# A change to a kernel

A Trainium2 kernel in Tile for eight cores. Each change is traced through the code before it is run; then its result is given, and at the end why.

## The inputs

From the reference program:

~~~python
D_MODEL = 1024
BATCH = 1
SEQ = 512
DEPTH = 1
N_MEM = 256
GRID_W = 64
EPS = 1e-6
ATT_HEADS = 8
ATT_KV_HEADS = 2
ATT_HEAD_DIM = 64
ATT_Q_DIM = ATT_HEADS * ATT_HEAD_DIM
ATT_KV_DIM = ATT_KV_HEADS * ATT_HEAD_DIM
ATT_BLOCK = 128
ROPE_THETA = 10000.0
ROPE_PAIRS_PER_AXIS = ATT_HEAD_DIM // 4
HG_HEADS = 4
HG_HEAD_K = 128
HG_HEAD_V = 128
HG_KEY_DIM = HG_HEADS * HG_HEAD_K
HG_VAL_DIM = HG_HEADS * HG_HEAD_V
HG_CHUNK = 32
MIX_WIDTH = ATT_Q_DIM + HG_VAL_DIM
IN_SPLITS = (ATT_Q_DIM, ATT_KV_DIM, ATT_KV_DIM, HG_KEY_DIM, HG_KEY_DIM, HG_KEY_DIM, HG_VAL_DIM, HG_VAL_DIM)
N_IN = ATT_Q_DIM + 2 * ATT_KV_DIM + 3 * HG_KEY_DIM + 2 * HG_VAL_DIM
X_HEADS = 4
X_HEAD_DIM = D_MODEL // X_HEADS
D_FF = 2816
CONV_W = 3
kernel_name = "hymba_axial_gqa_hgrn2_sandwich_convffn"
_drawn_inputs = setup_float32
def setup_float32(seed: int = 0) -> dict:
    key = jax.random.key(0)
    ks = jax.random.split(key, 22)
    f32 = jnp.float32
    L = DEPTH
    def nrm(k, shape, scale):
        return jax.random.normal(k, shape, f32) * scale
    def gain(k, shape):
        return 1.0 + nrm(k, shape, 0.05)
    return {
        "x": nrm(ks[0], (BATCH, SEQ, D_MODEL), 1.0),
        "mem": nrm(ks[1], (BATCH, N_MEM, D_MODEL), 1.0),
        "pre_mix_g": gain(ks[2], (L, D_MODEL)),
        "w_in": nrm(ks[3], (L, D_MODEL, N_IN), D_MODEL ** -0.5),
        "q_norm_g": gain(ks[4], (L, ATT_HEAD_DIM)),
        "k_norm_g": gain(ks[5], (L, ATT_HEAD_DIM)),
        "hg_lb": nrm(ks[6], (2, L + 1, HG_KEY_DIM), 0.5),
        "hg_out_norm_g": gain(ks[7], (L, HG_HEAD_V)),
        "w_out": nrm(ks[8], (L, MIX_WIDTH, D_MODEL), MIX_WIDTH ** -0.5),
        "post_mix_g": gain(ks[9], (L, D_MODEL)),
        "pre_x_g": gain(ks[10], (L, D_MODEL)),
        "mem_norm_g": gain(ks[11], (L, D_MODEL)),
        "w_xq": nrm(ks[12], (L, D_MODEL, D_MODEL), D_MODEL ** -0.5),
        "w_xkv": nrm(ks[13], (L, D_MODEL, 2 * D_MODEL), D_MODEL ** -0.5),
        "w_xo": nrm(ks[14], (L, D_MODEL, D_MODEL), D_MODEL ** -0.5),
        "post_x_g": gain(ks[15], (L, D_MODEL)),
        "pre_ffn_g": gain(ks[16], (L, D_MODEL)),
        "w_up": nrm(ks[17], (L, D_MODEL, 2 * D_FF), D_MODEL ** -0.5),
        "conv_w": nrm(ks[18], (L, CONV_W, 2 * D_FF), CONV_W ** -0.5),
        "conv_b": nrm(ks[19], (L, 2 * D_FF), 0.02),
        "w_down": nrm(ks[20], (L, D_FF, D_MODEL), D_FF ** -0.5),
        "post_ffn_g": gain(ks[21], (L, D_MODEL)),
    }
def setup_float32(seed=0):
    import zlib
    import numpy as np
    out = dict(_drawn_inputs(seed))
    spreads = {}
    factors = {'q_norm_g': 8.0, 'k_norm_g': 8.0, 'conv_b': 4.099, 'hg_lb': 2.879}
    for name, (base, spread) in spreads.items():
        noise = np.random.default_rng([zlib.crc32(name.encode()), seed]).standard_normal(out[name].shape)
        drawn = base * np.exp(spread * noise) if base else spread * noise
        out[name] = jnp.asarray(drawn.astype(out[name].dtype))
    for name, factor in factors.items():
        out[name] = (out[name] * factor).astype(out[name].dtype)
    return out
def setup_inputs():
    return {k: jnp.asarray(v).astype(jnp.bfloat16) for k, v in setup_float32(0).items()}
~~~

## The kernel

This version passes the check below.

~~~python
import numpy as np
import ml_dtypes
from concourse import mybir
import concourse.bass as bass
from concourse.kernels.custom_comms.mesh import tile_mesh_allgather_device, tile_mesh_alltoall_device
AF = mybir.ActivationFunctionType
ALU = mybir.AluOpType
AX = mybir.AxisListType
BF = mybir.dt.bfloat16
F32 = mybir.dt.float32
GROUPS = [list(range(8))]
EPS = 1e-6
LEVELS = (256, 128, 64, 32, 16, 8, 4, 2, 1)
def input_shard_spec():
    return {
        "mem": (None, "hbm", None),
        "w_xq": (None, None, ("core_a", "core_b")),
        "w_xo": (None, ("core_a", "core_b"), None),
        "hg_lb": (None, None, ("core_a", "core_b", "hbm")),
    }
def _constants():
    p = np.arange(128)
    ident = np.eye(128, dtype=np.float32)
    rot = np.zeros((128, 128), np.float32)
    for i in range(0, 128, 2):
        rot[i + 1, i] = -1.0
        rot[i, i + 1] = 1.0
    shift = np.zeros((128, 64), np.float32)
    shift[64 + np.arange(64), np.arange(64)] = 1.0
    bd = (p[:, None] // 64 == p[None, :] // 64).astype(np.float32) / 64.0
    pair = (p[:, None] % 64 == p[None, :] % 64).astype(np.float32)
    masks = []
    for b in (8, 4, 2, 1):
        same = p[:, None] // (2 * b) == p[None, :] // (2 * b)
        masks.append((same & (p[:, None] // b != p[None, :] // b)).astype(np.float32))
    masks.append(ident)
    cb = np.concatenate([ident, shift, bd] + masks, axis=1).astype(ml_dtypes.bfloat16)
    t = np.arange(512)
    inv = np.power(np.float32(10000.0), -np.arange(16, dtype=np.float32) / np.float32(16)).astype(np.float32)
    ang = np.concatenate([(t // 64)[:, None].astype(np.float32) * inv, (t % 64)[:, None].astype(np.float32) * inv], axis=1)
    rep = (p % 64) // 2
    cos = np.cos(ang)[:, rep].T.astype(np.float32)
    sin = np.sin(ang)[:, rep].T.astype(np.float32)
    parity = (p[:, None] // 64 == (np.arange(8)[None, :] % 2)).astype(np.float32)
    cf = np.concatenate([rot, pair, cos, sin, ident], axis=1).astype(np.float32)
    return cb, cf, parity
def kernel(tc, ins, outs):
    nc = tc.nc
    sy, ve, sc, gp, te = nc.sync, nc.vector, nc.scalar, nc.gpsimd, nc.tensor
    cb_np, cf_np, par_np = _constants()
    cb_d = nc.inline_tensor(cb_np, name="cb_const")
    cf_d = nc.inline_tensor(cf_np, name="cf_const")
    par_d = nc.inline_tensor(par_np, name="par_const")
    pid = sy.partition_id()
    pid_p = gp.partition_id()
    with tc.sbuf_pool(name="sb", bufs=1) as sb, tc.psum_pool(name="ps", bufs=1) as ps:
        sc.preload_act_table_set("natural_log_exp_and_others")
        def mm(name="mm"):
            return ps.tile([128, 512], F32, name=name, tag="mm", bufs=5)
        def trp(name="tr"):
            return ps.tile([128, 8, 128], BF, name=name, tag="tr", bufs=2)
        xx = sb.tile([128, 2, 4, 1024], BF, name="xx", tag="big16")
        xt, xs = xx[:, 0], xx[:, 1]
        xr = ins["x"][0].rearrange("(i p) d -> p i d", p=128)
        w_in = ins["w_in"][0].rearrange("(k p) n -> p k n", p=128)
        cb = sb.tile([128, cb_np.shape[1]], BF, name="cb")
        galA = sb.tile([8, 128], BF, name="galA")
        sy.dma_start(out=cb[:, 0:128], in_=cb_d[:, 0:128])
        sy.dma_start(out=xt[:, 0, :], in_=xr[:, 0, :])
        sy.dma_start(out=galA[:], in_=ins["pre_mix_g"][0].rearrange("(k p) -> k p", p=128))
        galB = sb.tile([2, 128], BF, name="galB")
        for d in range(2):
            sy.dma_start(out=galB[:, d * 64:d * 64 + 64], in_=ins["hg_lb"][d])
        for i in range(1, 4):
            sy.dma_start(out=xt[:, i, :], in_=xr[:, i, :])
        LR = sb.tile([128, 9, 2, 512], BF, name="LR", tag="LR")
        L, R = {}, {}
        for bi, b in enumerate(LEVELS):
            L[b] = LR[:, bi, 0]
            R[b] = LR[:, bi, 1]
        gall = sb.tile([44, 128], BF, name="gall")
        gp.memset(gall[:], 0.0)
        def after(op, dep, kind=mybir.DependencyClass.NoSync):
            tc.add_manual_dep(op.ins, dep.ins.name, mybir.DependencyInfo(kind, mybir.DependencyReason.DATA))
        def zero_level(bi, dep=None):
            op = gp.memset(LR[:, bi].rearrange("p a t -> p (a t)").bitcast(F32), 0.0)
            if dep is not None:
                after(op, dep)
        gp.dma_start(out=gall[33:34, 0:64], in_=ins["q_norm_g"][0:1, :])
        gp.dma_start(out=gall[33:34, 64:128], in_=ins["k_norm_g"][0:1, :])
        gp.dma_start(out=gall[32:33, :], in_=ins["hg_out_norm_g"][0:1, :])
        for i, nm in ((8, "mem_norm_g"), (16, "pre_x_g"), (36, "pre_ffn_g")):
            gall_op = gp.dma_start(out=gall[i:i + 8, :], in_=ins[nm][0].rearrange("(k p) -> k p", p=128))
        for bi in (8, 0, 1):
            zero_level(bi, gall_op)
        hw = sb.tile([128, 8192], BF, name="hw", tag="hw")
        xT = hw[:, 0:4096].rearrange("p (k t) -> p k t", k=8)
        Wa = hw[:, 4096:5632].rearrange("p (k t) -> p k t", k=8)
        Wv = hw[:, 5632:7168].rearrange("p (k t) -> p k t", k=8)
        Wc = hw[:, 7168:8192].rearrange("p (k t) -> p k t", k=8)
        sy.dma_start(out=Wa[:, :, 0:64], in_=w_in[:, :, bass.ds(pid * 64 + 1280, 64)])
        sy.dma_start(out=Wa[:, :, 64:128], in_=w_in[:, :, bass.ds(pid * 64 + 1792, 64)])
        sy.dma_start(out=Wc[:, :, 0:64], in_=w_in[:, :, bass.ds(pid * 64, 64)])
        sy.dma_start(out=Wc[:, :, 64:128], in_=w_in[:, :, bass.ds((pid // 4) * 64 + 512, 64)])
        sy.dma_start(out=Wa[:, :, 128:192], in_=w_in[:, :, bass.ds(pid * 64 + 768, 64)])
        sy.dma_start(out=Wv[:, :, 0:128], in_=w_in[:, :, bass.ds((pid // 2) * 128 + 2304, 128)])
        sy.dma_start(out=Wv[:, :, 128:192], in_=w_in[:, :, bass.ds((pid // 4) * 64 + 640, 64)])
        sy.dma_start(out=cb[:, 128:], in_=cb_d[:, 128:])
        cf = sb.tile([128, cf_np.shape[1]], F32, name="cf")
        sy.dma_start(out=cf[:], in_=cf_d[:])
        par = sb.tile([128, 1], F32, name="par")
        sy.dma_start(out=par[:], in_=par_d[:, bass.ds(pid, 1)])
        memt = sb.tile([128, 1024], BF, name="memt", tag="tb", bufs=3)
        sy.dma_start(out=memt[:], in_=ins["mem"][0])
        w_xkv = ins["w_xkv"][0].rearrange("(k p) n -> p k n", p=128)
        memw = sb.tile([128, 9216], BF, name="memw", tag="memw")
        wk = memw[:, 0:2048].rearrange("p (k n) -> p k n", k=8)
        wv = memw[:, 2048:4096].rearrange("p (k n) -> p k n", k=8)
        wq = memw[:, 4096:6144].rearrange("p (k n) -> p k n", k=8)
        wo = memw[:, 6144:8192].rearrange("p (k n) -> p k n", k=2)
        sy.dma_start(out=wq, in_=ins["w_xq"][0].rearrange("(k p) n -> p k n", p=128))
        sy.dma_start(out=wk, in_=w_xkv[:, :, bass.ds((pid // 2) * 256, 256)])
        sy.dma_start(out=wv, in_=w_xkv[:, :, bass.ds((pid // 2) * 256 + 1024, 256)])
        sy.dma_start(out=wo, in_=ins["w_xo"][0].rearrange("(k p) n -> p k n", p=128))
        whg = sb.tile([128, 8, 512], BF, name="whg", tag="whg")
        sy.dma_start(out=whg[:], in_=w_in[:, :, 2816:3328])
        wout = sb.tile([128, 8, 1024], BF, name="wout", tag="wout")
        w_out = ins["w_out"][0].rearrange("(k p) n -> p k n", p=128)
        for i in range(4):
            sy.dma_start(out=wout[:, 2 * i:2 * i + 2], in_=w_out[:, 2 * i:2 * i + 2])
        xown = sb.tile([128, 512], BF, name="xown")
        for h in range(2):
            sy.dma_start(out=xown[h * 64:h * 64 + 64, :], in_=ins["x"][0][bass.ds(pid * 64, 64), h * 512:h * 512 + 512])
        gb = sb.tile([128, 3, 512], BF, name="gb")
        for j, nm in enumerate(("post_mix_g", "post_x_g", "post_ffn_g")):
            for h in range(2):
                sy.dma_start(out=gb[h * 64:h * 64 + 64, j, :], in_=ins[nm][0:1, h * 512:h * 512 + 512].partition_broadcast(64))
        ident = cb[:, 0:128]
        shift = cb[:, 128:192]
        bd = cb[:, 192:320]
        masks = [cb[:, 320 + 128 * i:448 + 128 * i] for i in range(5)]
        rot = cf[:, 0:128]
        pair = cf[:, 128:256]
        cos = cf[:, 256:768]
        sin = cf[:, 768:1280]
        identf = cf[:, 1280:1408]
        ones = sb.tile([128, 512], BF, name="ones")
        ve.memset(ones[:], 1.0)
        o128 = sb.tile([128, 128], BF, name="o128")
        ve.memset(o128[:], 1.0 / 128.0)
        mhalf = sb.tile([128, 8], F32, name="mhalf")
        ve.memset(mhalf[:], -0.5)
        epst = sb.tile([128, 1], F32, name="epst")
        ve.memset(epst[:], EPS)
        E1 = sb.tile([128, 512], BF, name="E1")
        ve.memset(E1[:], 1.0)
        def tf(name):
            return sb.tile([128, 512], F32, name=name, tag="tf", bufs=6)
        order = tc.manual_schedule(engines={mybir.EngineType.PE, mybir.EngineType.Activation, mybir.EngineType.DVE})
        order.__enter__()
        ss = sb.tile([128, 4], F32, name="ss")
        mv = sb.tile([128, 4], F32, name="mv")
        rs = sb.tile([128, 4], F32, name="rs")
        rsb = sb.tile([128, 3, 4], BF, name="rsb")
        zp = mm("zp")
        for _ in range(5):
            te.matmul(zp[:], lhsT=ones[:, 0:128], rhs=ones[:], start=True, stop=True, skip_group_check=True)
        gpsA = ps.tile([128, 8], BF, name="gpsA", tag="tr", bufs=2)
        te.transpose(gpsA[:], galA[:], ident[0:8, 0:8])
        gtA = sb.tile([128, 8], F32, name="gtA")
        gtB = sb.tile([128, 8], BF, name="gtB")
        ve.tensor_copy(gtA[:], gpsA[:])
        ve.tensor_copy(gtB[:], gpsA[:])
        gpsB = ps.tile([128, 2], BF, name="gpsB", tag="mm", bufs=5)
        te.transpose(gpsB[:], galB[:], ident[0:2, 0:2])
        gtL = sb.tile([128, 2], F32, name="gtL")
        ve.tensor_copy(gtL[:], gpsB[:])
        lbm = sb.tile([128, 8], F32, name="lbm")
        ve.tensor_tensor(lbm[:, 0:1], gtL[:, 0:1], gtL[:, 1:2], ALU.max)
        ve.tensor_scalar(lbm[:, 1:3], gtL[:, 0:2], lbm[:, 0:1], None, ALU.subtract)
        def sq_x(i):
            junk = sb.tile([128, 1024], BF, name="junk", tag="tb", bufs=3)
            sc.activation(junk[:], xt[:, i, :], AF.Square, accum_out=ss[:, i:i + 1])
        def ev_x(i, tp):
            ve.tensor_copy(xT[:, :, i * 128:i * 128 + 128], tp[:])
        VA = sb.tile([128, 4, 192], BF, name="VA")
        vps = []
        def v_mm(i2):
            vp = mm("vp")
            for i1 in range(2):
                i = i2 * 2 + i1
                for k in range(8):
                    te.matmul(vp[:, i1 * 192:i1 * 192 + 192], lhsT=xT[:, k, i * 128:i * 128 + 128], rhs=Wv[:, k, :], start=k == 0, stop=k == 7)
            vps.append(vp)
        def v_ev(i):
            sc.mul(VA[:, i, :], vps[i // 2][:, (i % 2) * 192:(i % 2) * 192 + 192], rs[:, i:i + 1])
        V = VA[:, :, 0:128]
        AVd = sb.tile([128, 4, 2, 64], BF, name="AVd")
        Es, dfs = {}, {}
        EBIG = (256, 128, 64, 32)
        f, w = slice(0, 64), slice(64, 128)
        def lv_df(b, eng):
            n = 256 // b
            Dv = D[:].rearrange("p (n h b) -> p n h b", h=2, b=b)
            df = tf("df")
            dv = df[:].rearrange("p (n h b) -> p n h b", h=2, b=b)
            ref = Dv[:, :, 1, 0:1].to_broadcast([128, n, b])
            eng.tensor_tensor(dv[:, :, 0, :], ref, Dv[:, :, 0, :], ALU.subtract)
            dfs[b] = df
            return eng.tensor_tensor(dv[:, :, 1, :], Dv[:, :, 1, :], ref, ALU.subtract)
        def lv_exp(b, js=None):
            if b in EBIG:
                E = EE[:, EBIG.index(b)]
            else:
                E = sb.tile([128, 512], BF, name="E", tag="E", bufs=4)
            Es[b] = E
            if b >= 128:
                for j in (range(256 // b) if js is None else js):
                    m = j * 2 * b + b
                    c = m // 128 - 1
                    sc.activation(E[:, m - b:m], D[:, m - b:m], AF.Exp, bias=D[:, m:m + 1], scale=-1.0)
                    sc.activation(E[:, m:m + b], D[:, m:m + b], AF.Exp, bias=nD[:, c:c + 1], scale=1.0)
            else:
                sc.activation(E[:], dfs[b][:], AF.Exp)
        def lv_op(b, which, eng):
            def v(t):
                return t.rearrange("p (n h b) -> p n h b", h=2, b=b)
            E = E1 if b == 1 else Es[b]
            dst, src, part, half = {"Lf": (L, K, f, 0), "Lw": (L, K, w, 1), "Rf": (R, Q, f, 1), "Rw": (R, Q, w, 0)}[which]
            eng.tensor_tensor(v(dst[b])[part, :, half, :], v(E[:])[part, :, half, :], v(src[:])[part, :, half, :], ALU.mult)
        def lv_ops(b, pool=""):
            for which in ("Lf", "Lw", "Rf", "Rw"):
                lv_op(b, which, gp if which in pool.split() else ve)
        ops_ = ps.tile([128, 512], F32, name="ops", tag="acc", bufs=1)
        ams = {}
        send1 = sb.tile([128, 8, 64], BF, name="send1")
        zrow = send1[0:1].rearrange("p r j -> p (r j)")
        ve.memset(zrow, 0.0)
        def gram(b):
            gpz = mm("gpz")
            for i in range(4):
                s0 = i * 128
                te.matmul(gpz[:, s0:s0 + 128], lhsT=(L[b] if b else K)[:, s0:s0 + 128], rhs=(R[b] if b else Q)[:, s0:s0 + 128], start=True, stop=True)
            ams[b] = gpz
        def mask(b):
            Am = sb.tile([128, 4, 128], BF, name="Am", tag="Am", bufs=3)
            bi = (8, 4, 2, 1, 0).index(b)
            ve.tensor_tensor(Am[:], ams[b][:].rearrange("p (i t) -> p i t", i=4), masks[bi].unsqueeze(1).to_broadcast([128, 4, 128]), ALU.mult)
            ams[b] = Am
        def addv(b):
            for i in range(4):
                te.matmul(ops_[:, i * 128:i * 128 + 128], lhsT=V[:, i, :], rhs=ams[b][:, i, :], start=False, stop=False, skip_group_check=True)
        def warm(dst, n):
            for _ in range(n):
                te.matmul(dst[:], lhsT=ones[:, 0:128], rhs=ones[:], start=True, stop=True, skip_group_check=True)
        def fold(out, w, n, k0=0, k1=8):
            ve.tensor_tensor(out, w, gtB[:, k0:k1].unsqueeze(2).to_broadcast([128, k1 - k0, n]), ALU.mult)
        rbp = mm("rbp")
        for i in range(4):
            tp = trp()
            for k in range(8):
                te.transpose(tp[:, k, :], xt[:, i, k * 128:k * 128 + 128], ident)
            warm(zp, 1 if i < 3 else 5)
            sq_x(i)
            ev_x(i, tp)
            if i == 1:
                sc.activation(lbm[:, 3:5], lbm[:, 1:3], AF.Exp)
        fold(Wa[:, 0:2, 0:128], Wa[:, 0:2, 0:128], 128, 0, 2)
        ve.tensor_scalar(mv[:], ss[:], 1.0 / 1024, EPS, ALU.mult, ALU.add)
        sc.activation(rs[:], mv[:], AF.Ln)
        sc.activation(rs[:], rs[:], AF.Exp, scale=-0.5)
        fold(Wa[:, 2:5, 0:128], Wa[:, 2:5, 0:128], 128, 2, 5)
        fold(Wa[:, 5:8, 0:128], Wa[:, 5:8, 0:128], 128, 5, 8)
        ve.tensor_copy(rsb[:, 0, :], rs[:])
        ve.tensor_tensor(rsb[:, 1, :], rs[:], rsb[:, 0, :], ALU.subtract)
        ve.tensor_scalar(rsb[:, 2, :], mv[:], EPS, None, ALU.mult)
        rbc = sb.tile([128, 512], F32, name="rbc")
        Wp = sb.tile([128, 8, 128], F32, name="Wp", tag="A")
        Wh = sb.tile([128, 8, 128], BF, name="Wh")
        Wl = sb.tile([128, 8, 128], BF, name="Wl")
        for hf in range(2):
            h4 = slice(hf * 4, hf * 4 + 4)
            gp.tensor_tensor(Wp[:, h4], Wc[:, h4], gtA[:, h4].unsqueeze(2).to_broadcast([128, 4, 128]), ALU.mult)
        fold(Wh[:], Wc, 128)
        for hf in range(2):
            h4 = slice(hf * 4, hf * 4 + 4)
            wl_op = gp.tensor_tensor(Wl[:, h4], Wp[:, h4], Wh[:, h4], ALU.subtract)
        for bi in (5, 6, 7):
            zero_level(bi, wl_op)
        gps = ps.tile([128, 44], BF, name="gps", tag="tr", bufs=2)
        for k in range(8):
            te.matmul(zp[:], lhsT=Wa[:, k, 0:128], rhs=xT[:, k, :], start=k == 0, stop=k == 7)
            if k == 5:
                for i in range(4):
                    for a in range(2):
                        te.matmul(rbp[:, i * 128:i * 128 + 128], lhsT=rsb[:, a, i:i + 1].to_broadcast([128, 128]), rhs=ident, start=a == 0, stop=a == 1)
        sc.copy(rbc[:], rbp[:])
        cp = mm("cp")
        for k in range(8):
            te.matmul(cp[:], lhsT=Wh[:, k, :], rhs=xT[:, k, :], start=k == 0, stop=False)
        te.transpose(gps[:], gall[:], ident[0:44, 0:44])
        zr = tf("zr")
        ve.tensor_tensor(zr[:], zp[:], rbc[:], ALU.mult)
        ve.tensor_scalar(zr[:], zr[:], -40.0, None, ALU.max)
        ve.tensor_tensor(lbm[:, 5:6], lbm[:, 3:4], lbm[:, 4:5], ALU.add)
        ve.reciprocal(lbm[:, 5:6], lbm[:, 5:6])
        lb = sb.tile([128, 3], F32, name="lb")
        ve.tensor_tensor(lb[:, 0:1], lbm[:, 3:4], lbm[:, 5:6], ALU.mult)
        ve.tensor_tensor(lb[:, 1:2], lbm[:, 4:5], lbm[:, 5:6], ALU.mult)
        ve.tensor_scalar(lb[:, 0:1], lb[:, 0:1], 1e-18, None, ALU.max)
        ve.tensor_scalar(lb[:, 2:3], lb[:, 1:2], -1.0, None, ALU.mult)
        sc.activation(zr[:], zr[:], AF.Exp, scale=-1.0)
        sc.activation(zr[:], zr[:], AF.Ln, bias=1.0)
        gt = sb.tile([128, 44], F32, name="gt")
        fold(Wa[:, :, 128:192], Wa[:, :, 128:192], 64)
        ve.tensor_copy(gt[:], gps[:])
        for k in range(8):
            te.matmul(cp[:], lhsT=Wl[:, k, :], rhs=xT[:, k, :], start=False, stop=k == 7)
        qp = mm("qp")
        def qp_mm(k0, k1):
            for k in range(k0, k1):
                te.matmul(qp[0:64], lhsT=Wa[:, k, 128:192], rhs=xT[:, k, :], start=k == 0, stop=k == 7)
                te.matmul(qp[64:128], lhsT=Wa[:, k, 128:192], rhs=xT[:, k, :], start=k == 0, stop=k == 7)
        qp_mm(0, 4)
        sg = tf("sg")
        sc.activation(sg[:], zr[:], AF.Exp, scale=-1.0)
        X = tf("X")
        ve.memset(X[64:128, 0:1], 0.0)
        sc.activation(X[0:64, :], sg[0:64, :], AF.Ln, bias=lb[0:64, 0:1], scale=lb[0:64, 1:2])
        sc.activation(X[64:128, 1:512], sg[64:128, 0:511], AF.Ln, bias=lb[64:128, 0:1], scale=lb[64:128, 1:2])
        K = sb.tile([128, 512], BF, name="K")
        Q = sb.tile([128, 512], BF, name="Q")
        ve.tensor_scalar(K[:], sg[:], lb[:, 2:3], lb[:, 1:2], ALU.mult, ALU.add)
        fold(Wv[:, 0:4], Wv[:, 0:4], 192, 0, 4)
        cps = tf("cps")
        sc.mul(cps[:], cp[:], gt[:, 33:34])
        csq = sb.tile([128, 512], BF, name="csq", tag="jk", bufs=2)
        sc.activation(csq[:], cp[:], AF.Square)
        rp = mm("rp")
        te.matmul(rp[:], lhsT=rot, rhs=cps[:], start=True, stop=True)
        msp = mm("msp")
        te.matmul(msp[:], lhsT=bd, rhs=csq[:], start=True, stop=False, skip_group_check=True)
        for i in range(4):
            te.matmul(msp[:, i * 128:i * 128 + 128], lhsT=rsb[:, 2, i:i + 1].to_broadcast([128, 128]), rhs=ident, start=False, stop=True, skip_group_check=True)
        qp_mm(4, 8)
        y1 = tf("y1")
        y1_op = gp.tensor_tensor(y1[:], cps[:], cos, ALU.mult)
        D = sb.tile([128, 512], F32, name="D")
        ve.tensor_tensor_scan(D[:], ones[:], X[:], 0.0, ALU.mult, ALU.add)
        nD = sb.tile([128, 3], F32, name="nD")
        ve.tensor_scalar(nD[:], D[:].rearrange("p (a b) -> p a b", b=128)[:, 1:4, 0], -1.0, None, ALU.mult)
        lv_df(8, gp)
        df4_op = lv_df(4, gp)
        EE = sb.tile([128, 4, 512], BF, name="EE", tag="A")
        sc.activation(E1[:].rearrange("p (n h) -> p n h", h=2)[:, :, 0], X[:].rearrange("p (n h) -> p n h", h=2)[:, :, 1], AF.Exp)
        lv_exp(256)
        lv_exp(128, (0,))
        rst = tf("rst")
        sc.activation(rst[:], msp[:], AF.Ln)
        sc.activation(rst[:], rst[:], AF.Exp, scale=-0.5)
        fold(Wv[:, 4:8], Wv[:, 4:8], 192, 4, 8)
        vps = {}
        def v_mm(i):
            if i % 2 == 0:
                vps[i // 2] = mm("vp")
            vp, o = vps[i // 2], (i % 2) * 192
            for k in range(8):
                te.matmul(vp[:, o:o + 192], lhsT=xT[:, k, i * 128:i * 128 + 128], rhs=Wv[:, k, :], start=k == 0, stop=k == 7)
        v_mm(0)
        y2 = tf("y2")
        ve.tensor_tensor(y2[:], rp[:], sin, ALU.mult)
        ve.tensor_tensor(y2[:], y2[:], y1[:], ALU.add)
        lv_op(1, "Lf", ve)
        lv_op(1, "Lw", ve)
        lv_exp(128, (1,))
        y = sb.tile([128, 512], BF, name="y")
        ve.tensor_tensor(y[:], y2[:], rst[:], ALU.mult)
        lv_exp(8)
        kp = mm("kp")
        te.matmul(kp[0:64, :], lhsT=shift, rhs=y[:], start=True, stop=True)
        v_mm(1)
        kT = sb.tile([64, 512], BF, name="kT")
        sc.copy(kT[:], kp[0:64, :])
        qr = tf("qr")
        ve.tensor_tensor(qr[:], qp[:], rbc[:], ALU.mult)
        sq = tf("sq")
        ve.tensor_scalar(sq[:], qr[:], -40.0, None, ALU.max)
        lv_exp(4)
        v_ev(0)
        v_ev(1)
        sc.activation(sq[:], sq[:], AF.Exp, scale=-1.0)
        sc.activation(sq[:], sq[:], AF.Ln, bias=1.0)
        sc.activation(sq[:], sq[:], AF.Exp, scale=-1.0)
        lv_df(2, gp)
        hTo = sb.tile([128, 8, 64], BF, name="hTo")
        ho_op = gp.tensor_tensor(hTo[:], xT[:, :, bass.ds(pid_p * 64, 64)], gtA[:].unsqueeze(2).to_broadcast([128, 8, 64]), ALU.mult)
        after(ho_op, df4_op)
        for bi in (2, 3, 4):
            zero_level(bi, ho_op)
        rbo = sb.tile([128, 64], F32, name="rbo")
        rbo_op = gp.tensor_copy(rbo[:], rbc[:, bass.ds(pid_p * 64, 64)])
        after(rbo_op, df4_op)
        for b in (256, 128):
            lv_op(b, "Lf", ve)
            lv_op(b, "Lw", ve)
        mx = sb.tile([128, 4], F32, name="mx")
        spps = []
        for i in range(4):
            spp = mm("spp")
            te.matmul(spp[:], lhsT=y[0:64, i * 128:i * 128 + 128], rhs=kT[:], start=True, stop=True)
            spps.append(spp)
        v_mm(2)
        v_mm(3)
        wup = sb.tile([128, 8, 2, 352], BF, name="wup", tag="hw")
        w_up = ins["w_up"][0].rearrange("(k p) n -> p k n", p=128)
        for g in range(2):
            sy.dma_start(out=wup[:, :, g, :], in_=w_up[:, :, bass.ds(pid * 352 + g * 2816, 352)])
        cw = sb.tile([4, 2, 352], BF, name="cw")
        for g in range(2):
            sy.dma_start(out=cw[0:3, g, :], in_=ins["conv_w"][0][:, bass.ds(pid * 352 + g * 2816, 352)])
            sy.dma_start(out=cw[3:4, g, :], in_=ins["conv_b"][:, bass.ds(pid * 352 + g * 2816, 352)])
        for i in range(4):
            ve.reduce_max(mx[:, i:i + 1], spps[i][:], axis=AX.X)
        mxb = sb.tile([128, 4], BF, name="mxb")
        ve.tensor_scalar(mxb[:], mx[:], -1.0, None, ALU.mult)
        wqT = xx[:, 1, 2:4].rearrange("p a (k n) -> p a k n", k=8)
        def wq_tr(dc):
            tp = trp()
            for k in range(8):
                te.transpose(tp[:, k, :], wq[:, k, dc * 128:dc * 128 + 128], ident)
            return tp
        lv_df(64, gp)
        lv_df(32, gp)
        lv_df(16, gp)
        v_ev(2)
        v_ev(3)
        lv_exp(2)
        wqp = wq_tr(0)
        mtp = ps.tile([1, 512], BF, name="mtp", tag="mm", bufs=5)
        for i in range(4):
            te.transpose(mtp[0:1, i * 128:i * 128 + 128], mxb[:, i:i + 1], ident)
        nm = sb.tile([1, 512], BF, name="nm")
        ve.tensor_tensor(Q[:], qr[:], sq[:], ALU.mult)
        ve.tensor_copy(nm[:], mtp[:])
        tpm = trp()
        for k in range(8):
            te.transpose(tpm[:, k, :], memt[:, k * 128:k * 128 + 128], ident)
        mT = sb.tile([128, 8, 128], BF, name="mT", tag="tb", bufs=3)
        for d in range(2):
            gp.tensor_copy(AVd[:, :, d, :], VA[:, :, 128:192])
        PT = xx[:, 1, 0:2].rearrange("p a (b t) -> p (a b) t", b=2)
        gram(0)
        sc.copy(wqT[:, 0], wqp[:])
        def st(i):
            stp = mm("stp")
            te.matmul(stp[:], lhsT=kT[:, i * 128:i * 128 + 128], rhs=y[0:64, :], start=True, stop=False)
            te.matmul(stp[:], lhsT=ones[0:1, 0:128], rhs=nm[:], start=False, stop=True)
            sc.activation(PT[:, i, :], stp[:], AF.Exp, scale=0.125)
        def gram_ev(b):
            g_ = sb.tile([128, 4, 128], BF, name="gev", tag="gev", bufs=2)
            sc.copy(g_[:], ams[b][:].rearrange("p (i t) -> p i t", i=4))
            Am = sb.tile([128, 4, 128], BF, name="Am", tag="Am", bufs=3)
            bi = (8, 4, 2, 1, 0).index(b)
            gp.tensor_tensor(Am[:], g_[:], masks[bi].unsqueeze(1).to_broadcast([128, 4, 128]), ALU.mult)
            ams[b] = Am
        lv_op(1, "Rf", ve)
        lv_op(1, "Rw", ve)
        lv_ops(8, pool="Rw")
        gram_ev(0)
        st(0)
        st(1)
        lv_exp(64)
        gram(1)
        st(2)
        st(3)
        lv_ops(4, pool="Rw")
        te.matmul(ops_[:], lhsT=ones[0:1, 0:128], rhs=zrow, start=True, stop=False, skip_group_check=True)
        gram(8)
        lv_ops(2, pool="Rw")
        ve.tensor_tensor(mT[:], tpm[:], gt[:, 8:16].unsqueeze(2).to_broadcast([128, 8, 128]), ALU.mult)
        gram(4)
        gram_ev(1)
        lv_exp(32)
        lv_exp(16)
        lv_ops(64, pool="Rw")
        mask(8)
        den = mm("den")
        for i in range(4):
            te.matmul(den[:], lhsT=ones[:, 0:128], rhs=PT[:, i, :], start=i == 0, stop=i == 3)
        addv(0)
        oa = mm("oa")
        for i in range(4):
            te.matmul(oa[:], lhsT=AVd[:, i], rhs=PT[:, i, :], start=i == 0, stop=i == 3)
        mss = sb.tile([128, 4], F32, name="mss")
        rsmb = sb.tile([128, 2], BF, name="rsmb")
        rden = tf("rden")
        sc.activation(rden[:], den[:], AF.Ln)
        sc.activation(rden[:], rden[:], AF.Exp, scale=-1.0)
        lv_ops(32, pool="Rw")
        for b in (128, 256):
            lv_op(b, "Rf", ve)
            lv_op(b, "Rw", ve)
        mask(4)
        lv_ops(16)
        gram(2)
        wqp = wq_tr(1)
        addv(8)
        kps = mm("kps")
        for dc in range(2):
            for k in range(8):
                te.matmul(kps[:, dc * 128:dc * 128 + 128], lhsT=wk[:, k, dc * 128:dc * 128 + 128], rhs=mT[:, k, :], start=k == 0, stop=k == 7)
        junk = sb.tile([128, 1024], BF, name="junk", tag="tb", bufs=3)
        sc.activation(junk[:], memt[:], AF.Square, accum_out=mss[:, 0:1])
        sc.activation(mss[:, 1:2], mss[:, 0:1], AF.Ln, bias=epst[:], scale=1.0 / 1024)
        sc.activation(mss[:, 2:3], mss[:, 1:2], AF.Exp, scale=-0.5)
        sc.copy(wqT[:, 1], wqp[:])
        sendA = sb.tile([128, 8, 64], BF, name="sendA")
        ve.scalar_tensor_tensor(sendA[:], oa[:].rearrange("p (r j) -> p r j", r=8), par[:], rden[:].rearrange("p (r j) -> p r j", r=8), ALU.mult, ALU.mult)
        recvA = sb.tile([128, 8, 64], BF, name="recvA")
        tile_mesh_alltoall_device(tc, recvA[:], sendA[:], replica_groups=GROUPS, stream="a0")
        mask(2)
        ve.tensor_copy(rsmb[:, 0:1], mss[:, 2:3])
        ve.tensor_tensor(rsmb[:, 1:2], mss[:, 2:3], rsmb[:, 0:1], ALU.subtract)
        addv(1)
        addv(4)
        rmp = ps.tile([128, 128], F32, name="rmp", tag="mm", bufs=5)
        rmb = sb.tile([128, 128], F32, name="rmb")
        KT = sb.tile([128, 2, 128], BF, name="KT")
        gz = sb.tile([128, 256], F32, name="gz")
        sG = sb.tile([128, 8, 128], BF, name="sG")
        GA = sb.tile([128, 8, 8, 128], BF, name="GA")
        HA = sb.tile([128, 8, 1024], BF, name="HA", tag="big16")
        A = sb.tile([128, 4, 512], BF, name="A", tag="A")
        apA = [mm("apA"), mm("apA")]
        apB = []
        for i in range(4):
            ap_, s0 = apA[i // 2], i * 128
            o0 = (i % 2) * 256
            d0 = o0 + (i % 2) * 128
            te.matmul(ap_[:, d0:d0 + 128], lhsT=L[64][:, s0:s0 + 128], rhs=R[64][:, s0:s0 + 128], start=True, stop=False, skip_group_check=True)
            for j in range(2):
                c, o = s0 + j * 64, d0 + j * 64
                te.matmul(ap_[j * 64:j * 64 + 64, o:o + 64], lhsT=L[32][:, c:c + 64], rhs=R[32][:, c:c + 64], start=False, stop=False, skip_group_check=True)
            for j in range(4):
                c, o = s0 + j * 32, d0 + j * 32
                te.matmul(ap_[j * 32:j * 32 + 32, o:o + 32], lhsT=L[16][:, c:c + 32], rhs=R[16][:, c:c + 32], start=False, stop=True, skip_group_check=True)
            if i == 1:
                for a in range(2):
                    te.matmul(rmp[:], lhsT=rsmb[:, a:a + 1].to_broadcast([128, 128]), rhs=ident, start=a == 0, stop=a == 1)
                ve.tensor_copy(rmb[:], rmp[:])
                ve.tensor_tensor(KT[:], kps[:, 0:256].rearrange("p (a n) -> p a n", a=2), rmb[:].unsqueeze(1).to_broadcast([128, 2, 128]), ALU.mult)
        for i in range(4):
            s0, t1 = i * 128, (i ^ 1) * 128
            o1 = (i % 2) * 256 + ((i ^ 1) % 2) * 128
            te.matmul(apA[i // 2][:, o1:o1 + 128], lhsT=L[128][:, s0:s0 + 128], rhs=R[128][:, t1:t1 + 128], start=True, stop=True, skip_group_check=True)
        A2 = A[:].rearrange("p a t -> p (a t)")
        sc.copy(A2[:, 0:512], apA[0][:])
        ve.tensor_copy(A2[:, 512:1024], apA[1][:])
        for a in range(2):
            ap_ = mm("apB")
            t0 = 256 if a == 0 else 0
            for i1 in range(2):
                s0 = (a * 2 + i1) * 128
                te.matmul(ap_[:, i1 * 256:i1 * 256 + 256], lhsT=L[256][:, s0:s0 + 128], rhs=R[256][:, t0:t0 + 256], start=True, stop=True)
            apB.append(ap_)
        sc.copy(A2[:, 1024:1536], apB[0][:])
        ve.tensor_copy(A2[:, 1536:2048], apB[1][:])
        addv(2)
        for hf in range(2):
            gps_ = mm("gps_")
            for k4 in range(4):
                k = hf * 4 + k4
                for dc in range(2):
                    te.matmul(gps_[:, k4 * 128:k4 * 128 + 128], lhsT=wqT[:, dc, k, :], rhs=KT[:, dc, :], start=dc == 0, stop=dc == 1)
            if hf == 0:
                ve.tensor_copy(sG[:, 0:4, :], gps_[:].rearrange("p (k n) -> p k n", k=4))
        for i in range(4):
            t0 = 256 * (i // 2)
            te.matmul(ops_[:, t0:t0 + 256], lhsT=V[:, i, :], rhs=A2[:, i * 256:i * 256 + 256], start=False, stop=False, skip_group_check=True)
        for i in range(4):
            t0 = 256 * (1 - i // 2)
            te.matmul(ops_[:, t0:t0 + 256], lhsT=V[:, i, :], rhs=A2[:, 1024 + i * 256:1280 + i * 256], start=False, stop=True, skip_group_check=True)
        sd_op = sc.copy(send1[:], ops_[:].rearrange("p (r j) -> p r j", r=8))
        recv1 = sb.tile([128, 8, 64], BF, name="recv1")
        tile_mesh_alltoall_device(tc, recv1[:], send1[:], replica_groups=GROUPS, stream="a1")
        sc.copy(sG[:, 4:8, :], gps_[:].rearrange("p (k n) -> p k n", k=4))
        tile_mesh_allgather_device(tc, GA[:].rearrange("p r k n -> p r (k n)"), sG[:].rearrange("p k n -> p (k n)"), "R p f -> S p R f", replica_groups=GROUPS, stream="g")
        gtp = mm("gtp")
        for h in range(4):
            for k in range(8):
                te.matmul(gtp[:, h * 64:h * 64 + 64], lhsT=whg[:, k, h * 128:h * 128 + 128], rhs=hTo[:, k, :], start=k == 0, stop=k == 7)
        def rowmm(dst, chunks, start=True, stop=True):
            n = len(chunks)
            for j, (lt, rh) in enumerate(chunks):
                for h in range(2):
                    if isinstance(dst, tuple):
                        for c in range(2):
                            te.matmul(dst[c][h * 64:h * 64 + 64, 0:256], lhsT=lt, rhs=rh[:, h * 512 + c * 256:h * 512 + c * 256 + 256], start=start and j == 0, stop=stop and j == n - 1)
                    else:
                        te.matmul(dst[h * 64:h * 64 + 64, :], lhsT=lt, rhs=rh(h), start=start and j == 0, stop=stop and j == n - 1)
        attT = sb.tile([128, 4, 64], BF, name="attT")
        rva = recvA[:].rearrange("p (h two) j -> p h two j", two=2)
        ve.tensor_tensor(attT[:], rva[:, :, 0, :], rva[:, :, 1, :], ALU.add)
        vps_ = mm("vps_")
        for dc in range(2):
            for k in range(8):
                te.matmul(vps_[:, dc * 128:dc * 128 + 128], lhsT=wv[:, k, dc * 128:dc * 128 + 128], rhs=mT[:, k, :], start=k == 0, stop=k == 7)
        mp = (mm("mp"), mm("mp"))
        rowmm(mp, [(attT[:, j, :], wout[:, j, :]) for j in range(2)], stop=False)
        gg = sb.tile([128, 256], F32, name="gg")
        ve.tensor_tensor(gz[:].rearrange("p (h j) -> p h j", h=4), gtp[:, 0:256].rearrange("p (h j) -> p h j", h=4), rbo[:].unsqueeze(1).to_broadcast([128, 4, 64]), ALU.mult)
        ve.tensor_scalar(gg[:], gz[:], -40.0, None, ALU.max)
        sc.activation(gg[:], gg[:], AF.Exp, scale=-1.0)
        rv = recv1[:].rearrange("p (h two) j -> p h two j", two=2)
        osum = sb.tile([128, 4, 64], F32, name="osum")
        ve.tensor_tensor(osum[:], rv[:, :, 0, :], rv[:, :, 1, :], ALU.add)
        VT = sb.tile([128, 2, 128], BF, name="VT")
        ve.tensor_copy(VT[:], vps_[:, 0:256].rearrange("p (a n) -> p a n", a=2))
        osq = sb.tile([128, 256], BF, name="osq")
        osf = osum[:].rearrange("p h j -> p (h j)")
        sc.activation(osq[:], osf, AF.Square)
        sc.activation(gg[:], gg[:], AF.Ln, bias=1.0)
        sc.activation(gg[:], gg[:], AF.Exp, scale=-1.0)
        omp = mm("omp")
        te.matmul(omp[:, 0:256], lhsT=o128[:], rhs=osq[:], start=True, stop=True)
        rowmm(mp, [(attT[:, j, :], wout[:, j, :]) for j in range(2, 4)], start=False, stop=False)
        gate = sb.tile([128, 256], F32, name="gate")
        ve.scalar_tensor_tensor(gate[:], gz[:], gt[:, 32:33], gg[:], ALU.mult, ALU.mult)
        og = sb.tile([128, 256], F32, name="og")
        ve.tensor_tensor(og[:], osf, gate[:], ALU.mult)
        org = sb.tile([128, 256], F32, name="org")
        sc.activation(org[:], omp[:, 0:256], AF.Ln, bias=epst[:])
        sc.activation(org[:], org[:], AF.Exp, scale=-0.5)
        hps = []
        for hf in range(2):
            hps_ = mm("hps_")
            for dc in range(2):
                te.matmul(hps_[:], lhsT=VT[:, dc, :], rhs=wo[:, dc, hf * 512:hf * 512 + 512], start=dc == 0, stop=dc == 1)
            hps.append(hps_)
        recT = sb.tile([128, 4, 64], BF, name="recT")
        ve.tensor_tensor(recT[:].rearrange("p h j -> p (h j)"), og[:], org[:], ALU.mult)
        sH = sb.tile([128, 1024], BF, name="sH")
        sc.mul(sH[:, 0:512], hps[0][:], mss[:, 2:3])
        ve.tensor_scalar(sH[:, 512:1024], hps[1][:], mss[:, 2:3], None, ALU.mult)
        tile_mesh_allgather_device(tc, HA[:], sH[:], "R p f -> S p R f", replica_groups=GROUPS, stream="h")
        sp = (mm("sp"), mm("sp"))
        rowmm(mp, [(recT[:, j, :], wout[:, 4 + j, :]) for j in range(4)], start=False)
        lo, hi = slice(0, 256), slice(256, 512)
        def stat_gain(src, st, out, g):
            jk = sb.tile([128, 512], BF, name="jk", tag="jk", bufs=2)
            for c, sl_, co, so in ((0, lo, 1, hi), (1, hi, 0, lo)):
                sc.activation(jk[:, sl_], src[c][:, 0:256], AF.Square, accum_out=st[:, c:c + 1])
                ve.tensor_tensor(out[:, so], src[co][:, 0:256], g[:, so], ALU.mult)
        def pairsum(s, cols):
            pp = mm("pp")
            for c in range(cols):
                te.matmul(pp[:, 0:1], lhsT=pair, rhs=s[:, c:c + 1], start=c == 0, stop=c == cols - 1)
            return pp
        def rstd(dst, src):
            sc.activation(dst, src, AF.Ln, bias=epst[:], scale=1.0 / 1024)
            sc.activation(dst, dst, AF.Exp, scale=-0.5)
        st_ = sb.tile([128, 24], F32, name="st_")
        lo, hi = slice(0, 256), slice(256, 512)
        mpg = tf("mpg")
        stat_gain(mp, st_[:, 0:2], mpg, gb[:, 0, :])
        warm(sp[0], 2)
        pp1 = pairsum(st_[:, 0:2], 2)
        rstd(st_[:, 2:3], pp1[:, 0:1])
        x1 = sb.tile([128, 512], F32, name="x1")
        for c in (lo, hi):
            x1_op = ve.scalar_tensor_tensor(x1[:, c], mpg[:, c], st_[:, 2:3], xown[:, c], ALU.mult, ALU.add)
        warm(sp[0], 3)
        w_dn = ins["w_down"][0]
        wdn = []
        late = sb.tile([128, 8192], BF, name="late", tag="wout")
        wd_parts = [sb.tile([128, n, 3, 1024], BF, name=f"wd{gi}", tag=tag) for gi, (tag, n) in enumerate((("memw", 3), ("LR", 3), ("whg", 1)))]
        wds = [p_[:, i] for p_, n in zip(wd_parts, (3, 3, 1)) for i in range(n)] + [late[:, 4096:7168].rearrange("p (a n) -> p a n", a=3)]
        def load_wd(q, after):
            wd = wds[q]
            s = q
            for dma in (sy.dma_start(out=wd[:, 0:2, :], in_=w_dn[s * 352:s * 352 + 256, :].rearrange("(j p) n -> p j n", p=128)),
                        sy.dma_start(out=wd[0:96, 2, :], in_=w_dn[s * 352 + 256:s * 352 + 352, :])):
                tc.add_manual_dep(dma.ins, after.ins.name, mybir.DependencyInfo(mybir.DependencyClass.Sync, mybir.DependencyReason.DATA))
            wdn.append(wd)
        for q in range(4):
            load_wd(q, x1_op)
        x1T = sb.tile([128, 4, 128], BF, name="x1T")
        tps = [ps.tile([128, 2, 128], F32, name="tr", tag="tr", bufs=2) for _ in range(2)]
        gx = gt[:, 16:24].rearrange("p (h j) -> p j h", h=2)
        for j2 in range(2):
            for j in (2 * j2, 2 * j2 + 1):
                te.transpose(tps[j2][:, j % 2, :], x1[:, j * 128:j * 128 + 128], identf)
            if j2 == 0:
                warm(sp[0], 1)
            js = slice(2 * j2, 2 * j2 + 2)
            ve.tensor_tensor(x1T[:, js].rearrange("p j (h r) -> p j h r", h=2), tps[j2][:].rearrange("p j (h r) -> p j h r", h=2),
                             gx[:, js].unsqueeze(3).to_broadcast([128, 2, 2, 64]), ALU.mult)
        jk = sb.tile([128, 512], BF, name="jk", tag="jk", bufs=2)
        sc.activation(jk[:], x1[:], AF.Square, accum_out=st_[:, 3:4])
        GAv = GA[:].rearrange("p r k n -> p k r n")
        order_k = [(hf, j) for j2 in range(2) for hf in range(2) for j in (2 * j2, 2 * j2 + 1)]
        def sp_mm(ks, start, stop):
            for n, (hf, j) in enumerate(ks):
                for h in range(2):
                    for c in range(2):
                        te.matmul(sp[c][h * 64:h * 64 + 64, 0:256], lhsT=x1T[:, j, hf * 64:hf * 64 + 64], rhs=GAv[:, hf * 4 + j, h * 4 + c * 2:h * 4 + c * 2 + 2, :],
                                  start=start and n == 0, stop=stop and n == len(ks) - 1)
        sp_mm(order_k[0:4], True, False)
        pp2 = pairsum(st_[:, 3:4], 1)
        rstd(st_[:, 4:5], pp2[:, 0:1])
        ve.tensor_scalar(st_[:, 5:6], pp2[:, 0:1], 1.0 / 1024, EPS, ALU.mult, ALU.add)
        sm = sb.tile([128, 8], F32, name="sm")
        ve.tensor_scalar(sm[:, 7:8], st_[:, 4:5], 1.0 / 16, None, ALU.mult)
        sp_mm(order_k[4:8], False, True)
        yp = (mm("yp"), mm("yp"))
        warm(yp[0], 7)
        P = sb.tile([128, 2, 256], BF, name="P")
        rsm = sb.tile([128, 2], F32, name="rsm")
        Pn = sb.tile([128, 512], BF, name="Pn", tag="ph")
        for h in range(2):
            ve.reduce_max(sm[:, h:h + 1], sp[h][:, 0:256], axis=AX.X)
            ve.tensor_scalar(sm[:, 2 + h:3 + h], sm[:, h:h + 1], sm[:, 7:8], -1.0, ALU.mult, ALU.mult)
        PnT = sb.tile([128, 4, 128], BF, name="PnT")
        tps = [trp(), trp()]
        for h in range(2):
            sc.activation(P[:, h, :], sp[h][:, 0:256], AF.Exp, bias=sm[:, 2 + h:3 + h], scale=sm[:, 7:8], accum_out=sm[:, 4 + h:5 + h])
            ve.reciprocal(rsm[:, h:h + 1], sm[:, 4 + h:5 + h])
            ve.tensor_scalar(Pn[:, h * 256:h * 256 + 256], P[:, h, :], rsm[:, h:h + 1], None, ALU.mult)
        for h in range(2):
            for j in (2 * h, 2 * h + 1):
                te.transpose(tps[h][:, j, :], Pn[:, j * 128:j * 128 + 128], ident)
            ve.tensor_copy(PnT[:, 2 * h:2 * h + 2], tps[h][:, 2 * h:2 * h + 2, :])
        rowmm(yp, [(PnT[:, c, hh * 64:hh * 64 + 64], HA[:, (hh * 2 + c // 2) * 2 + c % 2, :]) for c2 in range(2) for hh in range(2) for c in (2 * c2, 2 * c2 + 1)])
        up0 = mm("up")
        warm(up0, 2)
        ypg = tf("ypg")
        stat_gain(yp, st_[:, 20:22], ypg, gb[:, 1, :])
        pp3 = pairsum(st_[:, 20:22], 2)
        jk = sb.tile([128, 512], BF, name="jk", tag="jk", bufs=2)
        ve.scalar_tensor_tensor(jk[:], x1[:], 2.0, ypg[:], ALU.mult, ALU.mult, accum_out=st_[:, 8:9])
        jk = sb.tile([128, 512], BF, name="jk", tag="jk", bufs=2)
        sc.activation(jk[:, hi], ypg[:, hi], AF.Square, accum_out=st_[:, 9:10])
        ve.scalar_tensor_tensor(jk[:, lo], ypg[:, lo], 1.0, ypg[:, lo], ALU.mult, ALU.mult, accum_out=st_[:, 14:15])
        rstd(st_[:, 7:8], pp3[:, 0:1])
        ve.tensor_scalar(st_[:, 10:11], st_[:, 9:10], st_[:, 7:8], st_[:, 8:9], ALU.mult, ALU.add)
        ve.tensor_scalar(st_[:, 15:16], st_[:, 14:15], st_[:, 7:8], None, ALU.mult)
        ve.tensor_scalar(st_[:, 11:12], st_[:, 7:8], 1.0 / 1024, None, ALU.mult)
        x2 = sb.tile([128, 512], F32, name="x2")
        for c in (lo, hi):
            ve.scalar_tensor_tensor(x2[:, c], ypg[:, c], st_[:, 7:8], x1[:, c], ALU.mult, ALU.add)
        warm(up0, 3)
        pp4 = mm("pp")
        te.matmul(pp4[:, 0:1], lhsT=pair, rhs=st_[:, 10:11], start=True, stop=False)
        te.matmul(pp4[:, 0:1], lhsT=pair, rhs=st_[:, 15:16], start=False, stop=True)
        sc.activation(st_[:, 13:14], pp4[:, 0:1], AF.Ln, bias=st_[:, 5:6], scale=st_[:, 11:12])
        sc.activation(st_[:, 13:14], st_[:, 13:14], AF.Exp, scale=-0.5)
        sc.preload_act_table_set("silu_and_others")
        h3 = sb.tile([128, 512], BF, name="h3", tag="ph")
        h3T = sb.tile([128, 4, 128], BF, name="h3T")
        h3A = late[:, 0:4096].rearrange("p (j r n) -> p j r n", j=4, r=8)
        gf = gt[:, 36:44].rearrange("p (h j) -> p j h", h=2)
        tps = [trp(), trp()]
        warm(up0, 4)
        for c in (lo, hi):
            ve.tensor_scalar(h3[:, c], x2[:, c], st_[:, 13:14], None, ALU.mult)
        for j in range(4):
            te.transpose(tps[j // 2][:, j, :], h3[:, j * 128:j * 128 + 128], ident)
        for j in range(4):
            ve.tensor_tensor(h3T[:, j].rearrange("p (h r) -> p h r", h=2), tps[j // 2][:, j].rearrange("p (h r) -> p h r", h=2),
                             gf[:, j].unsqueeze(2).to_broadcast([128, 2, 64]), ALU.mult)
            tile_mesh_allgather_device(tc, h3A[:, j], h3T[:, j], "R p f -> S p R f", replica_groups=GROUPS, stream=f"h3{j}")
        cwp = ps.tile([128, 6, 4], BF, name="cwp", tag="tr", bufs=2)
        for g in range(2):
            for j in range(3):
                w_ = 128 if j < 2 else 96
                te.transpose(cwp[0:w_, g * 3 + j, :], cw[:, g, j * 128:j * 128 + w_], ident[0:4, 0:4])
        cwt = sb.tile([128, 6, 4], F32, name="cwt")
        for g in range(2):
            ve.tensor_copy(cwt[:, g * 3:g * 3 + 2, :], cwp[:, g * 3:g * 3 + 2, :])
            ve.tensor_copy(cwt[0:96, g * 3 + 2, :], cwp[0:96, g * 3 + 2, :])
        warm(up0, 8)
        h3v = [h3A[:, j].rearrange("p r (h t) -> p h r t", h=2) for j in range(4)]
        dp = (ps.tile([128, 512], F32, name="dp", tag="acc", bufs=1), ps.tile([128, 512], F32, name="dp1", tag="tr", bufs=2))
        def up_mm(up, j, g, q):
            w_ = 128 if j < 2 else 96
            for h in range(2):
                op = te.matmul(up[0:w_, :], lhsT=wup[:, h * 4 + q, g, j * 128:j * 128 + w_], rhs=h3v[q][:, h], start=q == 0 and h == 0, stop=q == 3 and h == 1)
            return op
        recvs = []
        acts = [sb.tile([128, 8, 64], BF, name=f"act{j}") for j in range(3)]
        ve.memset(acts[2][96:128], 0.0)
        for j in range(3):
            w_ = 128 if j < 2 else 96
            ups = [up0 if j == 0 else mm("up"), mm("up")]
            if j == 0:
                for q in range(4):
                    for g in range(2):
                        op = up_mm(ups[g], j, g, q)
                        if q == 0 and g == 0:
                            up_op = op
                for q in range(4, 8):
                    load_wd(q, up_op)
            else:
                for g in range(2):
                    for q in range(4):
                        up_mm(ups[g], j, g, q)
            cv = [tf("cv0"), tf("cv1")]
            def taps(g, t0, t1, first):
                up, a_, c_ = ups[g], cv[g], cwt[0:w_, g * 3 + j, :]
                l0, r1 = max(t0, 1), min(t1, 511)
                if first:
                    sc.activation(a_[0:w_, t0:t1], up[0:w_, t0:t1], AF.Identity, bias=c_[:, 3:4], scale=c_[:, 1:2])
                else:
                    ve.scalar_tensor_tensor(a_[0:w_, l0:t1], up[0:w_, l0 - 1:t1 - 1], c_[:, 0:1], a_[0:w_, l0:t1], ALU.mult, ALU.add)
                    ve.scalar_tensor_tensor(a_[0:w_, t0:r1], up[0:w_, t0 + 1:r1 + 1], c_[:, 2:3], a_[0:w_, t0:r1], ALU.mult, ALU.add)
            sl = tf("sl")
            taps(0, 0, 512, True)
            taps(0, 0, 512, False)
            taps(1, 0, 512, True)
            sc.activation(sl[0:w_, :], cv[0][0:w_, :], AF.Silu)
            taps(1, 0, 512, False)
            if j == 2:
                sc.preload_act_table_set("natural_log_exp_and_others")
            act = acts[j]
            (ve if j == 2 else gp).tensor_tensor(act[0:w_].rearrange("p r j -> p (r j)"), sl[0:w_, :], cv[1][0:w_, :], ALU.mult)
            ra = late[:, 7168 + j * 512:7680 + j * 512] if j < 2 else sb.tile([128, 512], BF, name="ra2", tag="ph")[:]
            ra = ra.rearrange("p (r n) -> p r n", r=8)
            tile_mesh_alltoall_device(tc, ra, act[:], replica_groups=GROUPS, stream=f"ffn{j}")
            recvs.append((ra, w_))
        n = 0
        for j in range(3):
            ra, w_ = recvs[j]
            for s in range(8):
                for h in range(2):
                    for c in range(2):
                        te.matmul(dp[c][h * 64:h * 64 + 64, 0:256], lhsT=ra[0:w_, s, :], rhs=wdn[s][0:w_, j, h * 512 + c * 256:h * 512 + c * 256 + 256], start=n == 0, stop=n == 23)
                n += 1
        x3 = tf("x3")
        stat_gain(dp, st_[:, 16:18], x3, gb[:, 2, :])
        pp5 = pairsum(st_[:, 16:18], 2)
        rstd(st_[:, 18:19], pp5[:, 0:1])
        xo = sb.tile([128, 512], BF, name="xo")
        allx = sb.tile([128, 2, 8, 256], BF, name="allx", tag="big16")
        for i, c in enumerate((lo, hi)):
            ve.scalar_tensor_tensor(xo[:, c], x3[:, c], st_[:, 18:19], x2[:, c], ALU.mult, ALU.add)
            tile_mesh_allgather_device(tc, allx[:, i], xo[:, c], "R p f -> S p R f", replica_groups=GROUPS, stream=f"o{i}")
        order.__exit__(None, None, None)
        ov = outs[0][0].rearrange("(s r) n -> r s n", s=8)
        for i in range(2):
            for h in range(2):
                (sc if h else sy).dma_start(out=ov[:, :, h * 512 + i * 256:h * 512 + i * 256 + 256], in_=allx[h * 64:h * 64 + 64, i])
~~~

## The check

Each version is built for the chip and then run in the instruction-level simulator with its race detector on. The run must end, and the outputs must be finite and agree with the reference within bounds. A version can fail by a data race, a semaphore race, a deadlock, NaN or inf, wrong values, a read of memory that it has not written, or a refusal by the build. The simulator fills memory that was never written with NaN and refuses most reads of bytes that still belong to an earlier tile. Tile gives a tile its slot at its first write; tiles of one tag take their slots in the order in which the code first writes them, while other ready work may be reordered; a deadlock over slots is found when the kernel is built.

## Change 1, to the kernel above

~~~diff
--- before.py
+++ after.py
@@ -377,6 +377,7 @@
         ve.tensor_tensor(y[:], y2[:], rst[:], ALU.mult)
         lv_exp(8)
         kp = mm("kp")
+        warm(kp, 2)
         te.matmul(kp[0:64, :], lhsT=shift, rhs=y[:], start=True, stop=True)
         v_mm(1)
         kT = sb.tile([64, 512], BF, name="kT")
@@ -410,7 +411,6 @@
             te.matmul(spp[:], lhsT=y[0:64, i * 128:i * 128 + 128], rhs=kT[:], start=True, stop=True)
             spps.append(spp)
         v_mm(2)
-        v_mm(3)
         wup = sb.tile([128, 8, 2, 352], BF, name="wup", tag="hw")
         w_up = ins["w_up"][0].rearrange("(k p) n -> p k n", p=128)
         for g in range(2):
@@ -432,8 +432,6 @@
         lv_df(64, gp)
         lv_df(32, gp)
         lv_df(16, gp)
-        v_ev(2)
-        v_ev(3)
         lv_exp(2)
         wqp = wq_tr(0)
         mtp = ps.tile([1, 512], BF, name="mtp", tag="mm", bufs=5)
@@ -442,15 +440,15 @@
         nm = sb.tile([1, 512], BF, name="nm")
         ve.tensor_tensor(Q[:], qr[:], sq[:], ALU.mult)
         ve.tensor_copy(nm[:], mtp[:])
-        tpm = trp()
-        for k in range(8):
-            te.transpose(tpm[:, k, :], memt[:, k * 128:k * 128 + 128], ident)
+        v_mm(3)
         mT = sb.tile([128, 8, 128], BF, name="mT", tag="tb", bufs=3)
         for d in range(2):
             gp.tensor_copy(AVd[:, :, d, :], VA[:, :, 128:192])
         PT = xx[:, 1, 0:2].rearrange("p a (b t) -> p (a b) t", b=2)
         gram(0)
         sc.copy(wqT[:, 0], wqp[:])
+        v_ev(2)
+        v_ev(3)
         def st(i):
             stp = mm("stp")
             te.matmul(stp[:], lhsT=kT[:, i * 128:i * 128 + 128], rhs=y[0:64, :], start=True, stop=False)
@@ -466,9 +464,12 @@
         lv_op(1, "Rf", ve)
         lv_op(1, "Rw", ve)
         lv_ops(8, pool="Rw")
+        st(0)
         gram_ev(0)
-        st(0)
         st(1)
+        tpm = trp()
+        for k in range(8):
+            te.transpose(tpm[:, k, :], memt[:, k * 128:k * 128 + 128], ident)
         lv_exp(64)
         gram(1)
         st(2)
~~~

### Trace

1. The hunks, in order.
   - `warm(kp, 2)` adds two full [128,512] matmuls into `kp` (tag "mm", 5 slots).
   - `v_mm(3)` moves from behind `v_mm(2)` to behind the `nm` copy. It reads `xT` and `Wv` (tag "hw") and writes `vps[1]`.
   - `v_ev(2)` and `v_ev(3)` move from before `lv_exp(2)` to after `sc.copy(wqT[:, 0], wqp[:])`. They write `VA[:, 2]` and `VA[:, 3]`.
   - The `tpm` transposes (tag "tr", 2 slots) move behind `st(1)`.
   - `st(0)` moves ahead of `gram_ev(0)`.

2. Does `warm(kp, 2)` damage `kp`? Each trip writes 128x512 F32, one bank, with `start=True`. The real matmul on `kp[0:64, :]` also has `start=True, stop=True`. By the Trainium skill's PSUM page, a `first_mm` matmul clears the written bits of its bank and quadrants and overwrites. Rows 0–63 therefore hold only the shift product, and `sc.copy(kT[:], kp[0:64, :])` reads only those. `ones` is memset early. This closes.

3. Can `v_mm(3)` still read `hw` when `wup` (also tag "hw", one slot) has its DMA written earlier in the code? The release of `hw` depends on all its accessors, so the DMA into `wup` must wait for `v_mm(3)` too. Does `v_mm(3)` wait on that DMA in turn? Ahead of it on PE are `wq_tr(0)` and the `mtp` transposes, which need `wq`, `mxb` and slots. `mxb` needs the four `reduce_max` of the `spps`. None reads `wup` or `cw`, whose first PE readers are `up_mm` and the late `cwp` transposes. No cycle appears; the loads are only delayed.

4. Do the "mm" slots close into a cycle? From the scores on, the order is spp0..spp3, vp1, mtp, gpz(0), stp0, stp1, gpz(1). The four spp and vp1 fill five slots.
   - mtp, gpz(0), stp0 and stp1 take the four spp slots, each freed by a `reduce_max` that DVE issues before `mxb`.
   - gpz(1) then needs a slot, for instance vp1's, freed by `v_ev(3)`. On ACT that stands before the Exp of `st(0)`, and its producer `v_mm(3)` stands on PE before `gram(0)`.
   - gpz(0) needs `Q`, which DVE makes before the `nm` copy.

   Every wait points backward in the printed order, so no deadlock is found.

5. Is `tpm` written before its read? `tpm = trp()` and eight transposes now stand before `lv_exp(64)`; the reader `ve.tensor_tensor(mT[:], tpm[:], ...)` comes after `lv_ops(2, pool="Rw")`. The "tr" order stays wqp, tpm, wqp, and the first wqp is emptied by `sc.copy(wqT[:, 0], wqp[:])`, ahead of the second wqp. This closes.

6. Is `st(0)` before `gram_ev(0)` safe? `st(0)` needs `kT`, `y` and `nm`, all written above. `gram_ev(0)` still reads the `gpz` of `gram(0)`, held in `ams[0]`. Only ACT order changes, and neither result feeds the other.

7. Who writes `VA` before its readers now? `v_ev(i)` is `sc.mul(VA[:, i, :], ...)`, one row block per call. The printed order is:
   - `v_ev(0)`, `v_ev(1)` after `lv_exp(4)`;
   - then `for d in range(2): gp.tensor_copy(AVd[:, :, d, :], VA[:, :, 128:192])`;
   - then `gram(0)`, the `wqT` copy, and only then `v_ev(2)`, `v_ev(3)`.

   The copy covers all four blocks in each trip: d=0 reads blocks 0..3, columns 128–191, and d=1 the same. Blocks 2 and 3 have no writer at that point.

8. Could Tile order the copy after `v_ev(2)`? Dependencies come from the access history as instructions are traced. The copy is traced first, so against `v_ev(2)` it is a write-after-read: the later write waits for the copy. GpSimd is outside `manual_schedule`, but that freedom does not reverse a traced dependency. Could `VA` have older bytes there? `VA` is `sb.tile([128, 4, 192], BF, name="VA")` with its own tag, and only `v_ev` writes it. Blocks 2 and 3 are thus never written at the read.

9. Does the result matter? `oa` sums `AVd[:, i]` against `PT[:, i, :]` over i=0..3, so blocks 2 and 3 enter every column of `oa`, then `sendA`, the exchange and `attT`. The NaN fill would reach every output. The `V` half of blocks 2 and 3 is read only by `addv(0)` and later, after `v_ev(3)`, and is sound.

10. Weighing: slots, PSUM and the delayed `wup` load close. One fault is certain on every schedule: the GpSimd copies into `AVd` read `VA[:, 2:4, 128:192]` before anything writes it. NaN in `oa` is its consequence. The forecast is failure by a read of never-written memory.

Verdict before the run: it reads memory that it has not written, or goes out of bounds (chance of passing: 3 in 100).

### Result

The version read memory that it had not written, or went out of bounds.

~~~text
concourse.bass_interp.WorkerFailure: Worker process crashed during simulation: 1 (exit code 1), 2 (exit code 1), 3 (exit code 1), 4 (exit code 1), 5 (exit code 1), 6 (exit code 1), 7 (exit code 1), 8 (exit code 1)
Worker 1 raised RuntimeError: Attempt to read data for sbuf tensor VA_201 (id: 34) accessed memory that's partially uninitialized
(The other workers' errors are in this exception's `raised`, and on stderr.)
~~~

## Trying a fix

Step 7 already found this: the tensor `VA_201` (id 34) in worker 1's message is the tile `VA`, and "partially uninitialized" fits blocks 0 and 1 written, 2 and 3 not. The `AVd` loop must follow `v_ev(3)`; moving it keeps the change's later evacuations.

~~~diff
--- before.py
+++ after.py
@@ -443,6 +443,4 @@
         v_mm(3)
         mT = sb.tile([128, 8, 128], BF, name="mT", tag="tb", bufs=3)
-        for d in range(2):
-            gp.tensor_copy(AVd[:, :, d, :], VA[:, :, 128:192])
         PT = xx[:, 1, 0:2].rearrange("p a (b t) -> p (a b) t", b=2)
         gram(0)
@@ -450,4 +448,6 @@
         v_ev(2)
         v_ev(3)
+        for d in range(2):
+            gp.tensor_copy(AVd[:, :, d, :], VA[:, :, 128:192])
         def st(i):
             stp = mm("stp")
~~~

All four `v_ev` calls are now traced before the two copies, so each copy waits for every block of `VA`, and the `oa` matmuls still follow in the code. `AVd` has its own slot and no tile is added. The failing version reached simulation, so its slot order already built. What remains is a hidden fault in the delayed `hw` release or in the Pool order, which looks unlikely. Chance of passing: 93 in 100.

The patched version passed the check.

The run confirms that with the copies behind `v_ev(3)` the version passes; the patched version was not run on a chip. The patch cures the fault: both copies now wait for all four writes of `VA`. Beyond the failing version's unsound early read nothing is given up, and every hunk of the change stays, though none was tested alone. The printed code shows no other place to mend.

## Why change 1 failed

Deciding rule, from Tile's dependency tracking in code order: a read waits only for writes traced before it, and a write traced later waits for the read. Leaving GpSimd outside `manual_schedule` cannot reverse that.

In the passing kernel `v_ev(2)` and `v_ev(3)` stood before `lv_exp(2)`, ahead of the copies, and that place protected them.

A chip would be harmed too (not run): `AVd` blocks 2 and 3 would take whatever bytes lay there, and `oa` sums `AVd[:, i]` over all four `i`.

The trace in hindsight. The forecast of the trace was right. Steps 7 and 8 decided it, and they hold.

The NaN spread of step 9 was not seen: the simulator stopped at the read, which step 10 ranked as the fault, with NaN as its consequence. The patched version keeps `warm(kp, 2)`, the late `v_mm(3)`, the moved `tpm` transposes and `st(0)` ahead of `gram_ev(0)`, and it passed, so in the simulator the doubts of steps 2 to 6 raised no fault; on a chip they were not run.

To carry over. When the writes of some blocks of a tile are moved later, look for every reader of any of those blocks, on other engines as well, and check that in the code it still stands after the writes of the blocks that it reads: Tile orders a read only behind writes that come before it.
